# A change to a kernel

A Trainium2 kernel in raw Bass. Each change is traced through the code before it is run; then its result is given, and at the end why.

## The inputs

From the reference program:

~~~python
D_MODEL = 1024
BATCH = 1
SEQ = 512
DEPTH = 2
D_FF = 2816
EPS = 1e-6
FOURIER_GROUPS = 8
FOURIER_GROUP_DIM = 128
FOURIER_WIDTH = FOURIER_GROUPS * FOURIER_GROUP_DIM
DIL_PAIRS = ((128, 1), (512, 4), (2048, 16))
DIL_HEADS_PER_GROUP = 2
DIL_HEAD_DIM = 64
DIL_HEADS = DIL_HEADS_PER_GROUP * len(DIL_PAIRS)
DIL_WIDTH = DIL_HEADS * DIL_HEAD_DIM
DIL_OUT_WIDTH = DIL_HEADS_PER_GROUP * DIL_HEAD_DIM
DIFF_HEADS = 4
DIFF_HEAD_DIM = 64
DIFF_QK_WIDTH = DIFF_HEADS * 2 * DIFF_HEAD_DIM
DIFF_V_DIM = 2 * DIFF_HEAD_DIM
DIFF_V_WIDTH = DIFF_HEADS * DIFF_V_DIM
SUBLN_EPS = 1e-5
Q_BLOCK = 128
IN_WIDTH = FOURIER_WIDTH + 3 * DIL_WIDTH + 2 * DIFF_QK_WIDTH + DIFF_V_WIDTH
N_BRANCHES = 3
NUM_BUCKETS = 32
MAX_DISTANCE = 1024
N_BIAS_HEADS = DIL_HEADS + DIFF_HEADS
NEG_INF = -1e30
DEPTH_2 = 1
MEM_LEN = 256
ATTN_HEADS = 8
ATTN_KV_HEADS = 2
ATTN_HEAD_DIM = 64
ATTN_GROUP = ATTN_HEADS // ATTN_KV_HEADS
WINDOW = 128
ATTN_BLOCK = 128
ROPE_THETA = 10000.0
DN_HEADS = 4
def setup_inputs(seed=0):
    out = dict(first_inputs(seed))
    for name, value in second_inputs(seed + 1).items():
        if name != "x":
            out[name + "_2"] = value
    return out
def setup_inputs(seed=0):
    import zlib
    import numpy as np
    out = dict(_drawn_inputs(seed))
    spreads = {}
    factors = {'b_gate': 7.071,
     'g_dn_out_2': 4.432,
     'attn_sink_2': 8.0,
     'g_mix_post_2': 3.453,
     'g_cross_pre_2': 4.494,
     'g_mem_2': 2.917,
     'g_cross_post_2': 13.168,
     'g_ffn_pre_2': 11.047,
     'g_ffn_post_2': 22.847}
    for name, (base, spread) in spreads.items():
        noise = np.random.default_rng([zlib.crc32(name.encode()), seed]).standard_normal(out[name].shape)
        drawn = base * np.exp(spread * noise) if base else spread * noise
        out[name] = __import__('jax').numpy.asarray(drawn.astype(out[name].dtype))
    for name, factor in factors.items():
        out[name] = (out[name] * factor).astype(out[name].dtype)
    return out
~~~

## The kernel

This version passes the check below. Parts that the changes do not touch are left out, as marked.

~~~python
from contextlib import ExitStack, contextmanager
import numpy as np
import concourse.bass as bass
from concourse import mybir
F32 = mybir.dt.float32
F32R = mybir.dt.float32r
I32 = mybir.dt.int32
ALU = mybir.AluOpType
ACT = mybir.ActivationFunctionType
AX = mybir.AxisListType
ds = bass.ds
P = 128
S = 512
D = 1024
# ... lines 15 to 25 left out
class Count:
    def __init__(self, first, carrier=None):
        self.first = first
# ... lines 29 to 31 left out
    def now(self, key):
        value = self.n.get(key, self.first.get(key, 0))
        for reg, per in self.loops:
            if per.get(key, 0):
                value = reg * per[key] + value
        return value
    def up(self, key, by=1):
        self.n[key] = self.n.get(key, self.first.get(key, 0)) + by
        return by
    def next(self, key, by=1):
        self.up(key, by)
        return self.now(key)
    def take(self, key):
        value = self.now(key)
        self.up(key)
        return value
    @contextmanager
    def loop(self, eng, n, per):
        start = dict(self.n)
        if self.loops and self.carrier:
            eng.sem_inc(self.carrier, 1)
        with eng.Fori(0, n) as i:
            self.loops.append((i, per))
            yield i
            self.loops.pop()
        got = {k: v - start.get(k, self.first.get(k, 0)) for k, v in self.n.items()}
        got = {k: v for k, v in got.items() if v}
        assert got == {k: v for k, v in per.items() if v}, ("a loop's counts are", got, per)
        for k, v in got.items():
            self.n[k] += (n - 1) * v
# ... lines 62 to 76 left out
FREQ = P // 2
DFT_COLS = 2 * FREQ + 1 + 2 * HALF + EVEN
FOLDED = S // 2 + 2
FOURIER_JOBS = 106
# ... lines 81 to 84 left out
VEC_COLS = 1920
HEAD_OF = [6, 7, 8, 9, 0, 1, 2, 3, 4, 5]
KIND_OF = [0, 0, 0, 0, 1, 1, 2, 2, 3, 3]
# ... lines 88 to 94 stand in the diff
    },
    "act": {
# ... lines 97 to 109 stand in the diff
    n = np.abs(rel)
    far = np.floor(8 + np.log(np.maximum(n, 1) / 8) / np.log(1024 / 8) * 8).astype(int)
    return np.where(rel > 0, 16, 0) + np.where(n < 8, n, np.minimum(far, 15))
def constants():
# ... lines 114 to 122 left out
    signs = np.broadcast_to(1 - 2 * (j % 2), (P, EVEN))
# ... lines 124 to 138 left out
    rows = np.zeros((P, 8 * P))
# ... lines 140 to 150 left out
def mirrored_rows(w):
    groups = w.reshape(8, P, D)
# ... lines 153 to 157 left out
    for first in (0, 32, 64):
# ... lines 159 to 168 left out
def build(nc, jobs, x_in, small_in, mem_in, pos_in, vec_in, highest_in, lam_in, dft_in, eye_in,
          window_in, chunk_in, swap_in, rows8_in, out):
    NJ = jobs.shape[0]
    with ExitStack() as ctx:
# ... lines 173 to 180 left out
        u_hi = sb("u_hi", [P, KT, S], F32R)
# ... lines 182 to 184 left out
        T = sb("T", [P, 8, S])
        gr, sg, ur, hf, xsq, acc, std = (T[:, i] for i in range(7))
        rs = sb("rs", [P, S])
        ones = sb("ones", [P, P])
        pt = sb("pt", [P, 30, S])
        tab = sb("tab", [P, BIAS_COLS])
        eye = sb("eye", [P, P])
        stats = sb("stats", [P, 416])
# ... lines 193 to 199 stand in the diff
        ex = sb("ex", [P, 7, S])
        banks = ctx.enter_context(nc.psum_tensor("ps", [P, 8, S], F32))
        ps = [banks[:, i] for i in range(8)]
# ... lines 203 to 208 left out
        evac = [sem(f"evac{i}") for i in range(2)]
        mixed = [sem(f"mixed{i}") for i in range(2)]
        names = """loaded mixer_in tile_squared par_ready tab_full silu_done h_done
# ... lines 212 to 230 stand in the diff
        lane_names = """rows_in cross_full chunk_terms decay_done next_ready level_full turn_copied level_done
            gates_done values_ready keys_ready weights_ready query_out chunk_full y_copied outputs_done
# ... lines 233 to 236 left out
        FIRST |= {k: 1 for k in ("z_act", "vt_done", "sc_free", "tr_copied", "pv_copied",
                                 "ut_copied", "oT_done")}
        FIRST |= {"lo0": 2, "lo1": 2, "rope_done": 2, "rows_copied": 2}
        JOB = {f"{k}{s}": 1 for k in ("job", "evac") for s in range(2)}
        PJOB = {**JOB, "lo0": 2, "lo1": 2}
        AJOB = {**JOB, "raw0": 16, "raw1": 16, "slot0": 1, "slot1": 1, "half0": 1, "half1": 1}
        flat = pt[:, :, :].rearrange("p a n -> p (a n)")
        ident = eye[:, 0:P]
        QB, KB, VB, QC, KC, VC = 8, 11, 14, 17, 21, 25
# ... lines 246 to 249 left out
        SCORES = (2, 6)
# ... lines 251 to 258 left out
        middle, middle_highest = T[0:8, 5], T[0:8, 4, 192:288]
# ... lines 260 to 262 left out
        highest_w, highest_low_rows = m_hi[0:HIGHEST, 5:7], slice(32, 40)
        highest_u, highest_low_tokens = m_hi[0:HIGHEST, 4, 0:FOLDED], slice(64, 72)
        shares = pt[:, KB:KB + 3]
        nmax = stats[:, 0:24].rearrange("p (g t h) -> p g t h", g=3, t=4)
# ... lines 267 to 272 stand in the diff
        lamp = pt[0:64, 6, 0:4]
        subln = par[:, LAYER_COLS["subln"]:LAYER_COLS["subln"] + 1]
        def bias_of(i, first, n):
            start = BIAS_AT[i] + BIAS_N[i] - 1 - first
            return tab[:, start:start - n if start >= n else None:-1]
        def tokens(r, row):
            return row.rearrange("p (i c) -> p c i", c=4)[:, r]
        def natural(g, row):
            return row if g == 0 else row.rearrange("p (i c) -> p c i", c=4)
        def grouped(g, row):
            return row if g == 0 else row.rearrange("p (c i) -> p c i", c=4)
# ... lines 284 to 294 left out
        std_columns, rs_columns = stats[:, 392:396], stats[:, 396:400]
        rs_rows = ps[2]
        token_columns = ps[6]
# ... lines 298 to 329 left out
        def token_half(t):
            return slice(t * 256, t * 256 + 256)
        def half_bank(s, t):
# ... lines 333 to 338 stand in the diff
            i, j = f // 2, (f % 2) * 2 + t
            return pt[:, 24 + i, j * P:j * P + P]
# ... lines 341 to 348 left out
        CORNERS = (slice(0, 64), slice(64, 128))
# ... lines 350 to 457 left out
        def _(pool):
# ... lines 459 to 548 left out
            for l in range(LAYERS):
                first = (FOURIER_JOBS + l * PER["pe"]["job0"] * 2) // 2
# ... lines 551 to 585 left out
        def _(pe):
# ... lines 587 to 656 left out
            def job_of_tokens(s, t, hi, lo, bank, ready=None, stat=False, between=None):
                cs, out_half = token_half(t), ps[bank][:, token_half(t)]
                if t == 0:
                    pe.wait_ge(evac[s], c.take(f"evac{s}"))
                for k in range(KT):
                    if t == 0 and k in (0, KT // 2):
                        pe.wait_ge(lo_done[s], c.next(f"lo{s}"))
                    if ready:
                        pe.wait_ge(ready[0], ready[1] + KT * t + k + 1)
                    w = slice(k * P, k * P + P)
                    pe.matmul(out_half, w_hi[:, s, w], hi[:, k, cs], start=k == 0, stop=False)
                    pe.matmul(out_half, w_lo[:, s, w], hi[:, k, cs], start=False, stop=False)
                    last = pe.matmul(out_half, w_hi[:, s, w], lo[:, k, cs], start=False, stop=k == KT - 1)
                    if k == KT - 1:
                        if t:
                            last.then_inc(job_done[s], c.up(f"job{s}"))
                        elif not ready:
                            last.then_inc(tokens_full, 1)
                    elif t == 1 and k == KT // 2 - 1:
                        last.then_inc(job_half[s], 1)
                    if stat:
                        pe.wait_ge(tile_squared, c.next("tile_squared"))
                        mm = pe.matmul(ps[7][:, cs], ones[:, :], T[:, k, cs], start=k == 0, stop=k == KT - 1)
                        if t == 1 and k == KT - 1:
                            mm.then_inc(stat_done, c.up("stat"))
                    if between and between[0] == k:
                        between[1](between[2])
# ... lines 684 to 695 stand in the diff
                    pe.wait_ge(diag_done, c.next("diag"))
                    mm = pe.matmul(half_rows[t][:, r * P:r * P + P], ones[:, :], rs[:, r * P:r * P + P], start=True, stop=True)
                mm.then_inc(rs_full, c.up("rs_full"))
            def statistic(n=S):
                pe.wait_ge(acc_step, c.next("acc", 8))
                pe.matmul(ps[7][:, 0:n], ones[:, :], acc[:, 0:n], start=True, stop=True).then_inc(stat_done, c.up("stat"))
            def statistic_columns():
                pe.wait_ge(acc_step, c.next("acc", 8))
                for r in range(4):
                    mm = pe.matmul(ps[7][:, r:r + 1], acc[:, r * P:r * P + P], ones[:, 0:1], start=True, stop=True)
                mm.then_inc(stat_done, c.up("stat"))
            def rows_of_columns():
                for r in range(4):
                    pe.wait_ge(diag_done, c.next("diag"))
# ... lines 710 to 742 left out
            def fourier():
                def along_channels(j):
                    pe.wait_ge(z_act, c.take("z_act"))
                    for part in range(2):
                        for e in range(2):
                            at = (2 * part + e) * (FREQ + 1)
                            pe.matmul(ps[2][:, at:at + FREQ + 1], pt[:, 2 * j + e, part * P:part * P + P], dft_c, start=True, stop=True)
                    for part in range(2):
                        for e in range(2):
                            at = (2 * part + e) * FREQ
# ... lines 753 to 826 left out
            def dilated(g):
                v_tiles(g)
                v = pt[:, VB + g].rearrange("p (t n) -> p t n", t=4)
                for h in range(2):
                    free = c.take("sc_free")
# ... lines 832 to 849 left out
                    if h == 0:
                        pe.wait_ge(vt_done, c.now("vt_done"))
                    pe.wait_ge(pv_copied, c.take("pv_copied"))
# ... lines 853 to 860 left out
                    mm.then_inc(pv_full, c.up("pv_full"))
            def dense():
# ... lines 863 to 873 stand in the diff
                    mm.then_inc(sc_full, c.up("sc_full"))
                def transposes(u):
                    pe.wait_ge(prob_done, c.next("prob"))
                    pe.wait_ge(tr_copied, c.take("tr_copied"))
                    for k in range(4):
                        mm = pe.transpose(ps[4][:, k * P:k * P + P], T[:, 7, k * P:k * P + P], ident)
                    mm.then_inc(tr_full, c.up("tr_full"))
                def values(u):
                    pe.wait_ge(tr_copied, c.now("tr_copied"))
                    pe.wait_ge(pv_copied, c.take("pv_copied"))
# ... lines 884 to 899 left out
                for h in range(4):
# ... lines 901 to 903 left out
                    free = c.take("ut_copied")
# ... lines 905 to 1010 left out
            def window_attention():
# ... lines 1012 to 1019 left out
                def scores(u):
                    j, r = divmod(u, 4)
                    pe.wait_ge(sc_free, c.take("sc_free"))
                    lo, hi = max(r - 1, 0) * P, min(r + 2, 4) * P
# ... lines 1024 to 1067 left out
            def delta_net():
                free = c.now("ut_copied")
# ... lines 1070 to 1089 left out
                for d in range(2):
                    cs = tokens_of(d, 0)
                    g_bank, beta_bank = ((ps[2], ps[1]), (ps[4], ps[5]))[d]
                    for h in range(4):
                        row = rows8[:, (4 * d + h) * P:(4 * d + h) * P + P]
# ... lines 1095 to 1277 left out
            def update(d, s, m):
# ... lines 1279 to 1281 left out
                if m < 6:
                    for t in range(2):
                        for p in range(2):
                            for b in range(2):
                                rows, at = CORNERS[p], (2 * b + t) * 64
                                mm = pe.matmul(solve_banks[d][CORNERS[b], p, update_at + 64 * t:update_at + 64 * t + 64],
                                               xtc[rows, t * P + 64 * b:t * P + 64 * b + 64], ac[rows, at:at + 64], start=True, stop=True)
                else:
                    first, second = CORNERS[d], CORNERS[1 - d]
# ... lines 1291 to 1361 left out
        def _(act):
# ... lines 1363 to 1374 left out
            def pump(s):
                split(s, 0)
                split(s, 1)
# ... lines 1378 to 1390 left out
                act.activation(xsq[:, 0:n], tile(x, k, n), ACT.Square, scale=weight).then_inc(square_done, c.up("square"))
                act.activation(tile(u_hi, k, n), tile(x, k, n), ACT.Copy, scale=gain).then_inc(u_hi_done, c.up("u_hi"))
# ... lines 1393 to 1515 left out
            def dilated_out(g, h):
                hp = slice(64 * h, 64 * h + 64)
                act.wait_ge(pv_full, c.next("pv_full"))
                act.activation(natural(g, pt[hp, QB + g]), grouped(g, ps[5 + 2 * h][hp, :]), ACT.Copy).then_inc(pv_copied, c.up("pv_copied"))
            def dilated_row(i):
                g, rows = i % 3, rows_m if i < 3 else rows_z
                act.wait_ge(rows_full, c.next("rows_full"))
                act.activation(natural(g, rows[:, g]), grouped(g, ps[6 if i == 1 else 7][0:2, :]), ACT.Copy).then_inc(rows_copied, c.up("rows_copied"))
            def mix_exp():
                act.wait_ge(max_done, c.next("max"))
                act.activation(rows_m, rows_m, ACT.Exp).then_inc(mixw_exp, c.up("mixw"))
            def dense():
                def exps(u):
                    act.wait_ge(max_done, c.next("max"))
# ... lines 1530 to 1536 stand in the diff
                highest_along_tokens()
                exps(1)
                load_biases(range(3))
                c.up("m", 6)
                last_gate = c.next("evac1")
                c.up("job1")
                for u in range(16):
                    act.wait_ge(tr_full, c.next("tr_full"))
                    act.activation(T[:, 4 + u % 2], ps[4][:, :], ACT.Copy).then_inc(tr_copied, c.up("tr_copied"))
# ... lines 1546 to 1551 left out
                    if u == 14:
                        act.activation(stats[:, 80:81], eps[:, 1:2], ACT.Sqrt)
                    act.wait_ge(pv_full, c.next("pv_full"))
                    share = inverse_sums(u)[:, 0:1]
                    act.activation(pt[:, OC_OF[3 - u // 4], (u % 4) * P:(u % 4) * P + P], ps[5][:, 0:P], ACT.Copy, scale=share)
                    if u % 2:
# ... lines 1558 to 1560 left out
                        act.activation(odd_part, ps[5][:, HALF:S], ACT.Copy).then_inc(odd_copied, c.up("odd_copied"))
                    act.activation(T[:, 6, 0:P], ps[5][:, 0:P], ACT.Square, scale=share,
                                   accum_out=stats[:, 64 + u:65 + u]).then_inc(pv_copied, c.up("pv_copied"))
                    if u < 14:
                        mirrored_split(1 - u // 2 % 2, u % 2)
# ... lines 1566 to 1579 stand in the diff
                act.activation(pt[:, 7], pt[:, 7], ACT.Sigmoid, bias=bgate(0, 7)).then_inc(silu_done, c.up("silu"))
                act.wait_ge(evac[1], c.now("evac1"))
                upper(0, pt[:, MIX])
                for h in range(4):
                    act.wait_ge(ut_full, c.next("ut_full"))
                    act.activation(tile(m_hi, 1 + h), ps[7 - h % 2][:, :], ACT.Copy, scale=subln).then_inc(m_hi_done, c.up("m_hi"))
                    act.sem_inc(ut_copied, c.up("ut_copied"))
# ... lines 1587 to 1589 left out
                gate(ur, xsq, 1, ACT.Sigmoid, bgate(2, 0))
# ... lines 1591 to 1638 left out
            def step(ins):
                ins.then_inc(act_step, c.up("act"))
                act.wait_ge(act_step, c.now("act"))
            def column(at, k):
                return small[:, at + k:at + k + 1] if isinstance(k, int) else small[:, ds(k + at, 1)]
            def pairs(n):
                with c.loop(act, n, AJOB):
# ... lines 1646 to 1649 left out
            def squares(s, k):
                c.up(f"job{s}")
                act.wait_ge(evac[s], c.next(f"evac{s}"))
                act.activation(xsq, tile(pt, k), ACT.Square).then_inc(square_done, c.up("square"))
            def pairs_with_squares(at):
                with c.loop(act, 4, {**AJOB, "square": 2}) as i:
                    pump(1)
# ... lines 1657 to 1663 stand in the diff
                    squares(1, i * 2 + 1)
                    pump(0)
                    squares(0, i * 2 + 2)
                pump(1)
                squares(1, 5)
# ... lines 1669 to 1673 left out
            def squares_of_tokens(s, k, t):
                if t == 0:
                    act.wait_ge(tokens_kept, c.next("kept"))
# ... lines 1677 to 1683 stand in the diff
                act.activation(std_columns[:, cs], token_columns[:, cs], ACT.Sqrt, bias=eps[:, 0:1], scale=1.0 / D).then_inc(std_done, c.up("std"))
            def second():
                c.up("u", U_BEFORE)
                c.up("acc", ACC_BEFORE)
                act.dma_start(window, window_in).then_inc(tab2_in, 16)
                act.dma_start(swap, swap_in).then_inc(tab2_in, 16)
                act.dma_start(pos_i, bass.AP(pos_in.tensor, 0, [[0, P], [1, S]])).then_inc(tab2_in, 16)
                act.dma_start(rows8, rows8_in).then_inc(tab2_in, 16)
# ... lines 1692 to 1722 left out
                c.up("job0", 2)
                c.up("job1", 2)
# ... lines 1725 to 1729 left out
                deviation()
                pump(0)
                skip(0)
# ... lines 1733 to 1746 stand in the diff
                deviation_of_tokens(0)
                split(0, 1)
                squares_of_tokens(0, 14, 1)
# ... lines 1750 to 1770 left out
            def memory_values():
                act.wait_ge(job_done[1], c.now("job1"))
                for t in range(2):
                    for half in range(2):
                        out = pt[:, 24 + 2 * half:26 + 2 * half, :].rearrange("p i (m t n) -> p i m t n", m=2, t=2)[:, :, :, t]
                        ins = act.activation(out, value_bank(t, half)[:, :].rearrange("p (i m n) -> p i m n", i=2, m=2), ACT.Copy,
                                             scale=rs_mem_columns[:, t:t + 1])
                ins.then_inc(vm_done, 1)
            def window_attention():
# ... lines 1780 to 1783 left out
                def exps(u):
                    act.wait_ge(max_done, c.next("max"))
                    b, n = u % 2, window_keys(u % 4)
                    for m in range(2):
                        e = T[:, 2 * b + m, 0:n]
                        act.activation(e, e, ACT.Exp, scale=-1.0, bias=stats[:, 48 + 2 * b + m:49 + 2 * b + m],
                                       accum_out=stats[:, 52 + 2 * b + m:53 + 2 * b + m])
# ... lines 1791 to 1827 left out
            def delta_net():
# ... lines 1829 to 1844 left out
                def values(d, s):
                    ch = chunk_of(d, s)
                    act.wait_ge(chunk_full[d], output_count(s - 1))
                    for h in range(4):
                        ins = act.activation(four(VALUES[d])[:, h], pt[:, DV + h, tokens_of(d, s)], ACT.Copy,
                                             scale=bcol[:, ch, 4 * d + h:4 * d + h + 1])
                    ins.then_inc(values_ready[d], 1)
                def keys(d, s):
                    act.wait_ge(decay_done[d], decay_count(s))
                    act.wait_ge(chunk_full[d], state_count(s - 1))
                    for h in range(4):
                        ins = act.activation(four(KEYS[d])[:, h], ktok[:, h, tokens_of(d, s)], ACT.Copy,
                                             scale=decay_ends[d][s % 3][:, h:h + 1])
# ... lines 1858 to 1990 left out
            def cross():
# ... lines 1992 to 1995 left out
                        act.activation(tile(u_hi, 2 * h + f), ps[5 + f][:, :], ACT.Copy).then_inc(u_hi_done, c.up("u_hi"))
                for h in range(4):
                    pump(1)
                    for q2 in range(2):
                        act.wait_ge(max_done, c.next("max"))
                        for q in range(2):
                            ins = act.activation(T[:, 0, q * 256:q * 256 + 256], ps[2][:, q * 256:q * 256 + 256], ACT.Exp, scale=0.0625,
                                                 bias=stats[:, 48 + q:49 + q], accum_out=stats[:, 52 + q:53 + q])
# ... lines 2004 to 2049 left out
        def _(dve):
# ... lines 2051 to 2065 left out
            def step(ins):
                ins.then_inc(dve_step, c.up("dve"))
                dve.wait_ge(dve_step, c.now("dve"))
# ... lines 2069 to 2072 left out
                dve.tensor_tensor(acc[:, 0:n], acc[:, 0:n], xsq[:, 0:n], ALU.add).then_inc(acc_step, c.up("acc"))
# ... lines 2074 to 2141 left out
                        dve.tensor_copy(pt[:, VC + g - 1], ps[6][:, :]).then_inc(vt_done, c.up("vt_done"))
# ... lines 2143 to 2154 left out
                dve.tensor_copy(out[:, 2 * P:3 * P + 1:P], half[:, P:3 * P + 1:2 * P]).then_inc(folded, c.up("folded"))
# ... lines 2156 to 2174 left out
            def dilated(g):
# ... lines 2176 to 2178 left out
                dve.tensor_copy(pt[:, VB + g], ps[5][:, :]).then_inc(vt_done, c.up("vt_done"))
# ... lines 2180 to 2182 left out
                for h in range(2):
# ... lines 2184 to 2186 left out
                    if g == 0:
                        dve.memset(l[:, 0:64], -1e30)
                        dve.memset(l[:, 960:1024], -1e30)
                        for r in range(4):
                            lo, hi = (64 if r == 0 else 0), (192 if r == 3 else 256)
# ... lines 2192 to 2199 left out
                    dve.tensor_tensor(l4, l4, nmax[:, g, :, h:h + 1].broadcast_to([P, 4, n]), ALU.add).then_inc(max_done, c.up("max"))
                    of_job = lambda t: scaled_keys if KC <= t < VC else scaled
                    of_job(18 + 4 * g + 2 * h)(0, pt[:, 18 + 4 * g + 2 * h])
                    dve.wait_ge(exp_done, c.next("exp"))
                    dve.tensor_reduce(total[:, g, :, h], l4, AX.X, ALU.add).then_inc(total_done, c.up("total"))
                    dve.wait_ge(total_done, c.now("total"))
                    of_job(19 + 4 * g + 2 * h)(1, pt[:, 19 + 4 * g + 2 * h])
                    c.up("tr_full")
            def dilated_rows():
                c.up("rows", 3)
                dve.wait_ge(rows_copied, c.now("rows") + 2)
                least = pt[0:2, 29]
                step(dve.tensor_tensor(least, rows_m[:, 0], rows_m[:, 1], ALU.min))
# ... lines 2213 to 2219 stand in the diff
                    dve.wait_ge(mixw_exp, c.next("mixe"))
# ... lines 2221 to 2234 stand in the diff
                if i == 0:
                    dve.wait_ge(shares_in, c.next("shares", 32))
                if i in (0, 1, 3):
                    step(dve.tensor_tensor(dst, pt[:, QB + g], shares[:, g], ALU.mult))
                else:
                    step(dve.tensor_tensor(pt[:, MIX_PART if g == 1 else MIX], pt[:, MIX_PART], dst, ALU.add))
            def dense():
                def logits(u):
# ... lines 2243 to 2246 left out
                    dve.wait_ge(sc_full, c.next("sc_full"))
                    if u >= 2:
                        dve.wait_ge(prob_done, c.now("prob"))
                    dve.sem_inc(logits_ready, c.up("logits_ready"))
                    for m in range(2):
# ... lines 2252 to 2259 stand in the diff
                    if u:
                        dve.wait_ge(prob_done, c.now("prob"))
# ... lines 2262 to 2278 stand in the diff
                        unfolded_sums(u // 2 - 1)
                    elif u > 1:
# ... lines 2281 to 2294 stand in the diff
                dve.wait_ge(std_done, c.next("std"))
                step(dve.reciprocal(stats[:, 80:96], stats[:, 64:80]))
                step(dve.tensor_scalar(stats[:, 80:96], stats[:, 80:96], par[:, 50:51], None, ALU.mult))
                for h in range(4):
                    o = pt[:, OC_OF[h]].rearrange("p (t n) -> p t n", t=4)
                    dve.tensor_tensor(o, o, stats[:, 92 - 4 * h:96 - 4 * h, None].broadcast_to([P, 4, P]), ALU.mult).then_inc(oT_done, c.up("oT_done"))
# ... lines 2301 to 2362 left out
            def keep_tokens(s, t, dst, added):
                cs, kept_half = token_half(t), ps[half_bank(s, t)][:, token_half(t)]
                if t == 0:
                    dve.wait_ge(tokens_full, c.next("tokens"))
                else:
                    dve.wait_ge(job_done[s], c.next(f"job{s}"))
                if added:
                    ins = dve.tensor_tensor(dst[:, cs], dst[:, cs], kept_half, ALU.add)
                else:
                    ins = dve.tensor_copy(dst[:, cs], kept_half)
                if t == 0:
                    ins.then_inc(tokens_kept, c.up("kept"))
                else:
                    ins.then_inc(evac[s], c.up(f"evac{s}"))
            def add_token_squares(t):
                dve.wait_ge(square_done, c.next("square"))
                dve.wait_ge(acc_step, c.now("acc"))
                cs = token_half(t)
                dve.tensor_tensor(acc[:, cs], acc[:, cs], xsq[:, cs], ALU.add).then_inc(acc_step, c.up("acc"))
            def rms_of_tokens(t):
                dve.wait_ge(std_done, c.next("std"))
                step(dve.reciprocal(rs_columns[:, 2 * t:2 * t + 2], std_columns[:, 2 * t:2 * t + 2]))
# ... lines 2385 to 2393 stand in the diff
                dve.wait_ge(rs_full, c.next("rs_full"))
# ... lines 2395 to 2401 stand in the diff
                dve.tensor_tensor(acc, acc, xsq, ALU.add).then_inc(acc_step, c.up("acc"))
            def normed_term(k, at, gain):
                return dve.scalar_tensor_tensor(out=pt[:, k + at], in0=pt[:, k + at], scalar=column(TAIL[gain], k), in1=rs_rows[:, :],
                                                op0=ALU.mult, op1=ALU.mult).then_inc(term_done, c.up("term"))
            def normed_input(k):
                dve.scalar_tensor_tensor(out=tile(x, k), in0=tile(x, k), scalar=column(TAIL["g_final"], k), in1=rs_first[:, :],
                                         op0=ALU.mult, op1=ALU.mult).then_inc(x_done, c.up("x"))
# ... lines 2409 to 2449 left out
                        dve.tensor_copy(pt[:, AV], ps[6][:, :]).then_inc(vt_done, c.up("vt_done"))
# ... lines 2451 to 2538 left out
            def window_attention():
# ... lines 2540 to 2557 left out
                def shares(u):
# ... lines 2559 to 2588 left out
                def sums_of(chunks):
                    for ch in chunks:
                        cs = slice(ch * P, ch * P + P)
                        dve.tensor_tensor_scan(ahead[:, cs], ones[0:8, :], z[:, cs], 0.0, ALU.mult, ALU.add)
                        rev = slice(ch * P + P - 1, ch * P - 1 if ch else None, -1)
                        ins = dve.tensor_tensor_scan(back[:, rev], ones[0:8, :], z[:, rev], 0.0, ALU.mult, ALU.add)
                    step(ins)
# ... lines 2596 to 2629 left out
            def convolution(i):
# ... lines 2631 to 2635 left out
                for t in (0, 1, 3, 4):
                    to, frm = (slice(2 - t, S), slice(0, S - 2 + t)) if t < 2 else (slice(0, S + 2 - t), slice(t - 2, S))
# ... lines 2638 to 2759 left out
                    dve.tensor_tensor(o, o, stats[:, 16 + 4 * r:20 + 4 * r, None].broadcast_to([P, 4, P]), ALU.mult).then_inc(oT_done, c.up("oT_done"))
# ... lines 2761 to 2853 left out
                    dve.sem_inc(pv_copied, c.up("pv_copied"))
# ... lines 2855 to 2861 left out
                        dve.sem_inc(sc_free, c.up("sc_free"))
                        step(dve.reciprocal(share, stats[:, 52:54]))
                        p = T[:, 0].rearrange("p (q n) -> p q n", q=2)
                        dve.tensor_tensor(p, p, share[:, :, None].broadcast_to([P, 2, 256]), ALU.mult).then_inc(prob_done, c.up("prob"))
# ... lines 2866 to 2882 left out
                dve.tensor_tensor(acc, acc, first_square[:, k], ALU.add).then_inc(acc_step, c.up("acc"))
# ... lines 2884 to 2906 left out
    rows = []
    for kind, (at, size) in VEC.items():
# ... lines 2909 to 2980 left out
~~~

## The check

Each version is built for the chip and then run in the instruction-level simulator with its race detector on. The run must end, and the outputs must be finite and agree with the reference within bounds. A version can fail by a data race, a semaphore race, a deadlock, NaN or inf, wrong values, a read of memory that it has not written, or a refusal by the build. The simulator fills memory that was never written with NaN and refuses most reads of bytes that still belong to an earlier tile. The race detector takes semaphore waits and drains, with what follows from them, as order. Queue order serves between TensorE's matmuls and transposes, except in the row-tile case below; on another engine it does not order a compute instruction's write after an earlier compute instruction's read, whatever the distance. It also counts as data races, when nothing orders them, two engines on one PSUM bank and 32-partition quadrant, reads included; two matmuls from different row tiles of one tiling mode into one bank and quadrant; and two Pool instructions in which different Q7 cores both read or both write the same 16 partitions, the cores being counted from each operand's start partition. A wait on an engine's compute instruction covers its earlier compute instructions. Most reads of SBUF or PSUM bytes last written under another tensor's name are refused, padding included.

## Change 1, to the kernel above

~~~diff
--- before.py
+++ after.py
@@ -88,7 +88,7 @@
 PER = {
     "pe": {
         "u": 24, "lo0": 214, "evac0": 107, "acc": 24, "stat": 3, "job0": 107, "lo1": 214, "evac1": 107, "job1": 107, "m": 63,
-        "vt_done": 7, "vt_full": 7, "sc_free": 22, "sc_full": 22, "exp": 22, "tr_copied": 22, "tr_full": 22, "pv_copied": 22,
+        "vt_done": 7, "vt_full": 7, "sc_free": 6, "sc_full": 22, "exp": 22, "tr_copied": 22, "tr_full": 22, "pv_copied": 22,
         "pv_full": 22, "ut_copied": 4, "ut_full": 4, "total": 6, "rows_copied": 6, "rows_full": 6, "tab": 192, "z_act": 4,
         "z_full": 4, "pq": 5, "prob": 16, "oT_done": 4,
         "folded": 8, "middle": 1,
@@ -97,13 +97,13 @@
         "square": 24, "u_hi": 24, "raw0": 1712, "slot0": 107, "half0": 107, "raw1": 1712, "slot1": 107, "half1": 107, "stat": 3, "std": 4, "evac0": 107,
         "silu": 68, "job0": 107, "h": 53, "m_hi": 63, "job1": 107, "evac1": 107, "m": 63, "tab": 192, "max": 23, "exp": 22,
         "tr_full": 22, "tr_copied": 22, "pv_full": 22, "pv_copied": 22, "ut_full": 4, "ut_copied": 4, "rows_full": 6,
-        "rows_copied": 6, "z_full": 4, "z_act": 4, "pq": 5, "odd_copied": 8, "mixed0": 4, "mixed1": 4, "mixw": 1, "mixd": 1, "stored": 16, "shares": 32,
+        "rows_copied": 6, "z_full": 4, "z_act": 4, "pq": 5, "odd_copied": 8, "mixed0": 4, "mixed1": 4, "mixw": 1, "mixd": 2, "stored": 32, "shares": 32,
     },
     "dve": {
-        "dve": 93, "square": 24, "acc": 24, "u_hi": 24, "u": 24, "std": 4, "job0": 107, "evac0": 107, "job1": 107,
+        "dve": 90, "square": 24, "acc": 24, "u_hi": 24, "u": 24, "std": 4, "job0": 107, "evac0": 107, "job1": 107,
         "evac1": 107, "silu": 68, "h": 53, "m_hi": 63, "m": 63, "tab": 192, "vt_full": 7, "vt_done": 7, "sc_full": 22,
-        "sc_free": 22, "max": 23, "exp": 22, "total": 6, "tr_full": 22, "odd_copied": 8, "folded": 8, "middle": 1,
-        "rows": 6, "mixe": 1, "mixw": 1, "shares": 32, "prob": 16, "oT_done": 4, "pv_full": 22, "logits_ready": 16,
+        "sc_free": 6, "max": 23, "exp": 22, "total": 6, "tr_full": 22, "odd_copied": 8, "folded": 8, "middle": 1,
+        "rows": 6, "mixe": 1, "mixw": 2, "spread": 16, "shares": 32, "prob": 16, "oT_done": 4, "pv_full": 22, "logits_ready": 16,
     },
 }
 def bucket(rel):
@@ -193,7 +193,7 @@
         rs_mem = sb("rs_mem", [P, 256])
         rs_first = sb("rs_first", [P, S])
         rows_dram = nc.dram_tensor("rows_dram", (16, S), F32, kind="Internal").ap()
-        share_dram = nc.dram_tensor("share_dram", (2, 3 * S), F32, kind="Internal").ap()
+        share_dram = nc.dram_tensor("share_dram", (4, 2 * S), F32, kind="Internal").ap()
         small = sb("small", [P, NSMALL])
         par = sb("par", [P, LC])
         eps = sb("eps", [P, 3])
@@ -212,19 +212,19 @@
             m_hi_done m_ready square_done acc_step u_hi_done u_ready stat_done std_done dve_step act_step
             out_done z_full z_act folded middle_full middle_copied pq_full odd_copied vt_full vt_done
             sc_full sc_free max_done exp_done prob_done tr_full tr_copied pv_full pv_copied ut_full
-            ut_copied rows_full rows_copied mixw_exp mixw_done shares_stored shares_in oT_done total_done
+            ut_copied rows_full rows_copied mixw_exp mixw_done shares_stored shares_spread shares_in oT_done total_done
             x_done tab2_in rope_full rope_done conv_done conv_silu rows_step gain_squared angles_ready
             tables_ready tab3_in row_terms row_exps rows_stored pool_step vm_done diag_done rs_full
-            inner_loops logits_ready lam_done term_done x_added x_summed x_copied x_kept
+            inner_loops logits_ready lam_done last_squared term_done x_added x_summed x_copied x_kept
             key_squared key_sums bc_full bc_read columns_ready fill_full fill_copied mem_loaded
             input_squared input_added mem_squared mem_added query_norms tokens_full tokens_kept lam_in_done lam_full"""
         (loaded, mixer_in, tile_squared, par_ready, tab_full, silu_done, h_done,
          m_hi_done, m_ready, square_done, acc_step, u_hi_done, u_ready, stat_done, std_done, dve_step, act_step,
          out_done, z_full, z_act, folded, middle_full, middle_copied, pq_full, odd_copied, vt_full, vt_done,
          sc_full, sc_free, max_done, exp_done, prob_done, tr_full, tr_copied, pv_full, pv_copied, ut_full, ut_copied,
-         rows_full, rows_copied, mixw_exp, mixw_done, shares_stored, shares_in, oT_done, total_done, x_done, tab2_in,
+         rows_full, rows_copied, mixw_exp, mixw_done, shares_stored, shares_spread, shares_in, oT_done, total_done, x_done, tab2_in,
          rope_full, rope_done, conv_done, conv_silu, rows_step, gain_squared, angles_ready, tables_ready, tab3_in,
-         row_terms, row_exps, rows_stored, pool_step, vm_done, diag_done, rs_full, inner_loops, logits_ready, lam_done,
+         row_terms, row_exps, rows_stored, pool_step, vm_done, diag_done, rs_full, inner_loops, logits_ready, lam_done, last_squared,
          term_done, x_added, x_summed, x_copied, x_kept, key_squared, key_sums, bc_full, bc_read,
          columns_ready, fill_full, fill_copied, mem_loaded, input_squared, input_added, mem_squared, mem_added,
          query_norms, tokens_full, tokens_kept, lam_in_done, lam_full) = [sem(n) for n in names.split()]
@@ -267,6 +267,9 @@
         total = stats[:, 24:48].rearrange("p (g t h) -> p g t h", g=3, t=4)
         rows_m = flat[0:2, KB * S:(KB + 3) * S].rearrange("p (g n) -> p g n", g=3)
         rows_z = flat[0:2, VB * S:(VB + 3) * S].rearrange("p (g n) -> p g n", g=3)
+        rows_and_sum = flat[0:2, KB * S:(KB + 4) * S].rearrange("p (g n) -> p g n", g=4)
+        spread = pt[:, VB + 1, 0:32].rearrange("p (g n) -> p g n", g=4)
+        neg_lam = ps[5][:, P:P + 1]
         first_square = pt[:, 8:16]
         EARLY = 3
         lamv = pt[0:64, 5, 0:8]
@@ -333,6 +336,8 @@
             return s + 3 * t
         half_rows = [ps[2], ps[5]]
         HALF_TILES = [(k, t) for t in range(2) for k in range(KT)]
+        def share_rows(groups, first, parts, row, n):
+            return bass.AP(share_dram.tensor, first, [[row, parts], [2 * S, groups], [1, n]])
         def inverse_sums(u):
             return stats[:, 56 + 2 * (u % 3):58 + 2 * (u % 3)]
         def vm(f, t):
@@ -684,12 +689,15 @@
             def last_pair(hi, lo):
                 for s in range(2):
                     job_of_tokens(s, 0, hi, lo, half_bank(s, 0))
-                job_of_tokens(0, 1, hi, lo, half_bank(0, 1), between=(5, columns_of_tokens, 0))
-                job_of_tokens(1, 1, hi, lo, half_bank(1, 1), between=(4, rows_of_tokens, 0))
+                job_of_tokens(0, 1, hi, lo, half_bank(0, 1), between=(4, columns_of_tokens, 0))
+                job_of_tokens(1, 1, hi, lo, half_bank(1, 1), between=(2, rows_of_tokens, 0))
             def columns_of_tokens(t):
-                pe.wait_ge(acc_step, c.next("acc", 2 if t else 8))
+                pe.wait_ge(acc_step, c.next("acc", 1 if t else 7))
                 for r in (2 * t, 2 * t + 1):
-                    mm = pe.matmul(token_columns[:, r:r + 1], acc[:, r * P:r * P + P], ones[:, 0:1], start=True, stop=True)
+                    pe.matmul(token_columns[:, r:r + 1], acc[:, r * P:r * P + P], ones[:, 0:1], start=True, stop=False)
+                    if r % 2 == 0:
+                        pe.wait_ge(last_squared, c.next("last_squared"))
+                    mm = pe.matmul(token_columns[:, r:r + 1], xsq[:, r * P:r * P + P], ones[:, 0:1], start=False, stop=True)
                 mm.then_inc(stat_done, c.up("stat"))
             def rows_of_tokens(t):
                 for r in (2 * t, 2 * t + 1):
@@ -863,11 +871,12 @@
                 c.up("exp", 16)
                 def scores(u):
                     h, r = 3 - u // 4, u % 4
-                    free = c.take("sc_free")
-                    if u == 1:
+                    if u == 0:
+                        pe.wait_ge(sc_free, c.now("sc_free"))
+                    elif u == 1:
                         pe.wait_ge(rows_copied, c.now("rows_copied"))
                     else:
-                        pe.wait_ge(sc_free, free - (u > 0))
+                        pe.wait_ge(prob_done, c.now("prob") + 1)
                     for m in range(2):
                         hp = slice(64 * m, 64 * m + 64)
                         mm = pe.matmul(ps[SCORES[u % 2] + m][:, :], pt[hp, QC + h, r * P:r * P + P], pt[hp, KC + h], start=True, stop=True)
@@ -1530,7 +1539,8 @@
                     b = u % 2
                     for m in range(2):
                         e = T[:, 2 * b + m]
-                        ins = act.activation(e, e, ACT.Exp, scale=-1.0, bias=stats[:, 48 + 2 * b + m:49 + 2 * b + m],
+                        to = e if m else ps[SCORES[b]][:, :]
+                        ins = act.activation(to, e, ACT.Exp, scale=-1.0, bias=stats[:, 48 + 2 * b + m:49 + 2 * b + m],
                                              accum_out=stats[:, 52 + 2 * b + m:53 + 2 * b + m])
                     ins.then_inc(exp_done, c.up("exp"))
                 exps(0)
@@ -1566,14 +1576,19 @@
                     elif u == 14:
                         split(0, 0)
                     act.wait_ge(pv_copied, c.now("pv_copied"))
-                    if u == 10:
+                    if u == 0:
                         act.wait_ge(mixw_done, c.next("mixd"))
-                        act.dma_start(share_dram, rows_m.rearrange("p g n -> p (g n)")).then_inc(shares_stored, c.up("stored", 16))
-                    if u == 11:
+                        act.dma_start(share_rows(4, 0, 2, S, S), rows_and_sum).then_inc(shares_stored, c.up("stored", 16))
+                    if u == 1:
                         act.wait_ge(shares_stored, c.now("stored"))
-                        for h in range(2):
-                            act.dma_start(shares[64 * h:64 * h + 64].rearrange("p g n -> p (g n)"),
-                                          bass.AP(share_dram.tensor, h * 3 * S, [[0, 64], [1, 3 * S]])).then_inc(shares_in, c.up("shares", 16))
+                        act.dma_start(spread, share_rows(4, 0, P, 8, 8)).then_inc(shares_spread, 16)
+                    if u == 5:
+                        act.wait_ge(mixw_done, c.next("mixd"))
+                        act.dma_start(share_rows(3, 0, P, 8, 8), spread[:, 0:3]).then_inc(shares_stored, c.up("stored", 16))
+                    if u in (6, 7):
+                        h = u - 6
+                        act.wait_ge(shares_stored, c.now("stored"))
+                        act.dma_start(shares[64 * h:64 * h + 64], share_rows(3, h * S, 64, 0, S)).then_inc(shares_in, c.up("shares", 16))
                 act.activation(stats[:, 64:80], stats[:, 64:80], ACT.Sqrt, bias=eps[:, 1:2], scale=1.0 / P).then_inc(std_done, c.up("std"))
                 pump(1)
                 act.wait_ge(evac[1], last_gate)
@@ -1657,7 +1672,10 @@
                     squares(0, i * 2 + at)
                     pump(0)
                     squares(1, i * 2 + (at + 1))
+            def root_table():
+                act.activation(std_columns[:, 0:1], eps[:, 0:1], ACT.Sqrt)
             def last_squares():
+                root_table()
                 squares(0, 0)
                 with c.loop(act, 2, {**AJOB, "square": 2}) as i:
                     pump(1)
@@ -1677,7 +1695,11 @@
                 else:
                     c.up(f"job{s}")
                     act.wait_ge(evac[s], c.next(f"evac{s}"))
-                act.activation(xsq[:, token_half(t)], pt[:, k, token_half(t)], ACT.Square).then_inc(square_done, c.up("square"))
+                ins = act.activation(xsq[:, token_half(t)], pt[:, k, token_half(t)], ACT.Square)
+                if s == 0:
+                    ins.then_inc(square_done, c.up("square"))
+                else:
+                    ins.then_inc(last_squared, 1)
             def deviation_of_tokens(t):
                 act.wait_ge(stat_done, c.next("stat"))
                 cs = slice(2 * t, 2 * t + 2)
@@ -1733,14 +1755,18 @@
                 skip(1)
                 cross()
                 split(0, 1)
+                root_table()
                 squares(0, 8)
                 squares(1, 9)
-                with c.loop(act, 2, {**AJOB, "square": 2}) as i:
-                    pump(1)
-                    squares(0, i * 2 + 10)
-                    pump(0)
-                    squares(1, i * 2 + 11)
                 pump(1)
+                squares(0, 10)
+                pump(0)
+                squares(1, 11)
+                pump(1)
+                squares(0, 12)
+                pump(0)
+                pump(1)
+                squares(1, 13)
                 for s in range(2):
                     squares_of_tokens(s, 14 + s, 0)
                 split(0, 0)
@@ -2213,7 +2239,7 @@
                 step(dve.tensor_tensor(least, least, rows_m[:, 2], ALU.min))
                 dve.tensor_tensor(rows_m, pt[0:2, 29:30, :].broadcast_to([2, 3, S]), rows_m, ALU.subtract).then_inc(max_done, c.up("max"))
             def dilated_shares(part):
-                shared = pt[0:2, 29]
+                shared = rows_z[:, 0]
                 if part == 0:
                     c.up("rows", 3)
                     dve.wait_ge(rows_copied, c.now("rows") + 2)
@@ -2221,14 +2247,11 @@
                     step(dve.tensor_tensor(rows_z, rows_z, rows_m, ALU.mult))
                 elif part == 1:
                     step(dve.tensor_tensor(shared, rows_z[:, 0], rows_z[:, 1], ALU.add))
-                    step(dve.tensor_tensor(shared, shared, rows_z[:, 2], ALU.add))
-                elif part < 6:
-                    piece = slice((part - 2) * P, (part - 1) * P)
-                    step(dve.reciprocal(shared[:, piece], shared[:, piece]))
-                elif part == 6:
-                    dve.tensor_tensor(rows_m[:, 0:2], rows_m[:, 0:2], pt[0:2, 29:30, :].broadcast_to([2, 2, S]), ALU.mult)
+                    dve.tensor_tensor(shared, shared, rows_z[:, 2], ALU.add).then_inc(mixw_done, c.up("mixw"))
                 else:
-                    dve.tensor_tensor(rows_m[:, 2], rows_m[:, 2], shared, ALU.mult).then_inc(mixw_done, c.up("mixw"))
+                    dve.wait_ge(shares_spread, c.next("spread", 16))
+                    step(dve.reciprocal(spread[:, 3], spread[:, 3]))
+                    dve.tensor_tensor(spread[:, 0:3], spread[:, 0:3], spread[:, 3:4].broadcast_to([P, 3, 8]), ALU.mult).then_inc(mixw_done, c.up("mixw"))
             def mix_step(i):
                 g = (i + 1) // 2
                 dst = pt[:, MIX_PART + (g > 0)]
@@ -2252,8 +2275,6 @@
                         ins = dve.tensor_tensor_reduce(T[:, 2 * b + m], ps[SCORES[b] + m][:, :], bias_of(h, 384 - r * P, S), -1.0, 3e38,
                                                        ALU.add, ALU.min, stats[:, 48 + 2 * b + m:49 + 2 * b + m])
                     ins.then_inc(max_done, c.up("max"))
-                    dve.wait_ge(max_done, c.now("max"))
-                    dve.sem_inc(sc_free, c.up("sc_free"))
                 def probabilities(u):
                     b = u % 2
                     dve.wait_ge(exp_done, c.next("exp"))
@@ -2262,17 +2283,18 @@
                         dve.wait_ge(tr_full, c.next("tr_full"))
                     shares, ratio = inverse_sums(u), stats[:, 62:63]
                     step(dve.reciprocal(shares, stats[:, 52 + 2 * b:54 + 2 * b]))
-                    step(dve.scalar_tensor_tensor(out=ratio, in0=stats[:, 52 + 2 * b:53 + 2 * b], scalar=par[:, 49:50], in1=shares[:, 1:2],
+                    step(dve.scalar_tensor_tensor(out=ratio, in0=neg_lam, scalar=stats[:, 52 + 2 * b:53 + 2 * b], in1=shares[:, 1:2],
                                                   op0=ALU.mult, op1=ALU.mult))
-                    dve.scalar_tensor_tensor(out=T[:, 7], in0=T[:, 2 * b + 1], scalar=ratio, in1=T[:, 2 * b],
+                    dve.scalar_tensor_tensor(out=T[:, 7], in0=T[:, 2 * b + 1], scalar=ratio, in1=ps[SCORES[b]][:, :],
                                              op0=ALU.mult, op1=ALU.add).then_inc(prob_done, c.up("prob"))
                 logits(0)
                 logits(1)
+                dve.wait_ge(m_ready, c.now("m"))
+                step(dve.tensor_copy(neg_lam, par[:, 49:50]))
                 highest_along_tokens()
                 probabilities(0)
                 logits(2)
                 scaled(1, pt[:, 7])
-                share_part = {1: 2, 3: 3, 5: 4, 7: 5, 8: 6, 9: 7}
                 for u in range(1, 16):
                     probabilities(u)
                     if u % 2 == 0:
@@ -2281,14 +2303,10 @@
                         unfolded_gated(u // 2 - 1)
                     if u < 14:
                         logits(u + 2)
-                    if u in share_part:
-                        dilated_shares(share_part[u])
-                    if u == 13:
-                        mix_step(0)
-                        mix_step(1)
-                    if u == 15:
-                        for i in (2, 3, 4):
-                            mix_step(i)
+                    if u == 3:
+                        dilated_shares(2)
+                    if u in (9, 11, 13, 14, 15):
+                        mix_step((9, 11, 13, 14, 15).index(u))
                 c.up("tr_full")
                 unfolded_sums(7)
                 dve.sem_inc(h_done, c.up("h"))
@@ -2385,9 +2403,9 @@
                 for r in (2 * t, 2 * t + 1):
                     dve.tensor_scalar(rs[:, r * P:r * P + P], ident, rs_columns[:, r:r + 1], None, ALU.mult).then_inc(diag_done, c.up("diag"))
             def last_pair(at, added, gain):
-                for s in range(2):
-                    keep_tokens(s, 0, pt[:, at + 6 + s], added)
-                    add_token_squares(0)
+                keep_tokens(0, 0, pt[:, at + 6], added)
+                add_token_squares(0)
+                keep_tokens(1, 0, pt[:, at + 7], added)
                 rms_of_tokens(0)
                 keep_tokens(0, 1, pt[:, at + 6], added)
                 add_token_squares(1)
@@ -2395,7 +2413,6 @@
                 term_of_tokens(0, 0, at, gain)
                 keep_tokens(1, 1, pt[:, at + 7], added)
                 term_of_tokens(1, 0, at, gain)
-                add_token_squares(1)
             def add_squares():
                 dve.wait_ge(square_done, c.next("square"))
                 dve.wait_ge(acc_step, c.now("acc"))
~~~

### Trace

1. Hunks in order, with what each touches.
- PER: pe/dve `sc_free` 22→6, dve 93→90, `mixd` and `mixw` 1→2, `stored` 16→32, new `spread` 16.
- `share_dram` (2,3S)→(4,2S).
- New semaphores `shares_spread`, `last_squared`.
- New views `rows_and_sum`, `spread`, and `neg_lam = ps[5][:, P:P + 1]` in PSUM bank 5; helper `share_rows`.
- PE: `last_pair` positions moved; `columns_of_tokens` sums acc and xsq in ps[6].
- PE dense `scores` waits `prob_done` instead of `sc_free`.
- ACT `exps`: the m=0 result goes to PSUM bank 2 or 6.
- ACT share DMAs at u=0,1,5,6,7.
- ACT: `root_table`, `last_squared`, an unrolled squares loop.
- DVE: `dilated_shares` rewritten, `logits` loses its `sc_free`, the ratio reads `neg_lam`, mix steps move, `last_pair` loses an add.

2. Counts. DVE steps removed: the second `shared` add and four reciprocals, minus 5. Added: the `spread` reciprocal and the `neg_lam` copy, plus 2. 93-3=90. In the layer loop `sc_free` now rises only in `dilated`, 3 groups × 2 = 6, and `scores(0)` reads it with `now`. `mixw` has two increments, in parts 1 and 2. `stored` rises 16 at u=0 and 16 at u=5. All match.

3. Share path. `rows_and_sum` covers tiles KB..KB+3 = 11..14, and VB=14, so its group 3 is `rows_z[:, 0]`, which is `shared`. Does the DRAM layout agree? Store: offset p*512 + g*1024 + n. Spread load: p*8 + g*1024 + n; 128*8 = 1024. Final load: h*512 + g*1024 + n. The layouts agree, and the DRAM tensor is filled before it is read.

4. Share ordering. The u=1 load waits `shares_stored` 16. DVE at u=3 waits `shares_spread` 16. ACT at u=5 waits the second `mixw_done`, so the DRAM overwrite follows the completed read. At u=6 and u=7 ACT waits 32. `mix_step(0)` at u=9 waits 32 increments of `shares_in`. `spread` lies in tile 15, whose `rows_z[:, 1]` is consumed before the first `mixw_done`. This path closes.

5. Token columns. acc gets six full adds plus one token add before t=0, matching `c.next("acc", 7)`; t=1 adds one. Can ACT's second Square overwrite xsq while DVE still adds from it? For s=1, t=0 ACT waits the second `tokens_kept`, carried by `keep_tokens(1, 0, ...)`, which DVE issues after the add; a wait covers earlier instructions of that engine. For t=1 `evac[1]` does the same. In ps[6], each column opens with `start=True`, accumulates xsq and stops before the next column opens, so a later bit clear leaves its data alone. `last_squared` is waited once per call, at even r.

6. `root_table` writes one element of `std_columns`, rewritten later by ACT itself. The unrolled squares keep three `pump(1)` and two `pump(0)`, as the loop plus its tail did, and squares 10..13.

7. Score banks. `exps(u)` writes ps[2] or ps[6] after `max_done`, when DVE has read the scores. `probabilities(u)` reads them after `exp_done`. The next PE write is `scores(u+2)`. ACT may write fp32 to PSUM, and DVE takes one PSUM tensor input per instruction, so the operands are legal.

8. Which position does `c.now("prob") + 1` imply? DVE issues `probabilities(u)`, `logits(u+2)`, `probabilities(u+1)`. If `scores(u+2)` stood after `transposes(u)`, it would wait for prob(u+1), while DVE would wait for sc_full(u+2): a deadlock. Before `transposes(u)` it waits for prob(u), exactly what banks 2 and 6 need. The main PE loop is left out, but this is the natural position for that expression.

9. Who else uses bank 5 in this loop? ACT shows `act.activation(pt[:, OC_OF[...]...], ps[5][:, 0:P], ACT.Copy, scale=share)`, then the Square of `ps[5][:, 0:P]` with `pv_copied`, and on odd u a copy of `ps[5][:, HALF:S]`. Those values are PE's output, signalled by `pv_full`. Column 128 keeps its bytes because it lies outside 0:128 and 256:512. The bank is still shared. The Trainium skill's PSUM page says two different engines touching one bank and quadrant collide even at disjoint columns, reads against reads included.

10. What orders DVE's ratio read in `probabilities(u+1)` against ACT's bank 5 reads of iteration u-1? Take u=2, so DVE is in `probabilities(3)`.
- It waits `exp_done` of 3. `exps(0)` and `exps(1)` precede the loop, so `exps(3)` belongs to ACT iteration 1. The `u == 14` Sqrt preload sits before the bank reads, and the printed tail holds no exps, so `exps(3)` is issued before iteration 1's bank 5 reads and its completion does not cover them.
- It waits `tr_full` of 2. `transposes(2)` waits prob(2) and tr_copied take, which is copy 1, again before iteration 1's `pv_full` wait. PE takes `pv_copied` only in `values(2)`, after these transposes.
- Its own previous `prob_done` adds nothing from ACT.
- `unfolded_sums(0)` in DVE iteration 2 may wait `odd_copied` from ACT iteration 1. That is still before the Square of `ps[5][:, 0:P]`.
So no printed wait places the Square(1) before or after the ratio(3) read.

11. Is PE's write ordered? `values(u)` waits `tr_copied` `now`, which is copy u, and ACT cannot reach copy u+1 without `pv_full` of u, so `values(u)` must precede `transposes(u+1)`. DVE's ratio(u+1) starts after `tr_full` of u. PE's write of bank 5 starts after ACT's copy of the same transposes. Both follow tr_full(u), on two branches with no printed edge between them. An unseen `scores(u+3)` placed between `transposes(u)` and `values(u)` would hold PE back, and it would leave step 10 open.

12. Initial write: `step(dve.tensor_copy(neg_lam, par[:, 49:50]))` after `m_ready`. It precedes prob(0), hence values(0). The earlier users of bank 5 are partly in omitted lines, so this end stays undecided. It does initialise column 128.

13. Remaining places. `mix_step` at 9, 11, 13, 14, 15 runs 0..4 in order after the shares arrive. `uT` in ps[7] and ps[6] follows `transposes(15)`, which waited for the last prob, so DVE's read of bank 6 is over. Whether `highest_along_tokens` touches bank 2 or 6 is in left-out lines.

14. Weighing: DMA layout, counts, column accumulation and score-bank reuse close. The bank 5 scalar does not. It moved from SBUF `par` into a bank that PE writes and ACT reads each trip, and DVE's waits tie it to neither. No deadlock or wrong value precedes it. The forecast is a data race by PSUM bank conflict in the dense attention loop; the doubt is the left-out PE and ACT lines, which could hold a wait linking them.

Verdict before the run: it fails with a data race (chance of passing: 35 in 100).

### Result

The version failed with a data race.

~~~text
PsumBankConflict: PSUM bank conflict (core 0): DVE READ(ps) and the earlier PE WRITE(ps) both use PSUM bank 5, partitions 0-31, and nothing orders them: the earlier instruction is PE instruction #2705 and engine DVE is only synchronized with PE instructions through #2688.
Prior Instruction I-2682 :  PE Matmult out=[dt.float32@ps_set+2560:[[4096, 128], [1, 128]]] in=[dt.float32@pt_set+14720:[[15360, 128], [1, 128]], dt.float32@T_set+2432:[[4096, 128], [1, 128]]] start_tensor_calc=False stop_tensor_calc=True tile_size=(128, 128) tile_position=(0, 0)  update:S[pv_full]++1
Current Instruction I-13133 : DVE TensorScalarPtr wait:S[dve_step]>=R[DVE_tmp_13130] out=[dt.float32@stats_set+62:[[416, 128], [1, 1]]] in=[dt.float32@ps_set+2688:[[4096, 128], [1, 1]], dt.float32@stats_set+54:[[416, 128], [1, 1]], dt.float32@stats_set+59:[[416, 128], [1, 1]]] op0=AluOpType.mult reverse0=False op1=AluOpType.mult reverse1=False apply_transpose=False is_tensor_scalar_addr=False is_scalar_tensor_tensor=True is_tensor_tensor_scan=False negate_second_output=False  update:S[dve_step]++1
~~~

## Trying a fix

Steps 9 to 11 found it; step 11 names this pair. PE's `pv_full` matmul writes `ps_set+2560`, bank 5 columns 0:128; DVE's ratio reads `neg_lam` at `ps_set+2688`, column 128. Needs PE #2705, has #2688. The constant needs SBUF: `par` already holds it, without another wait per trip.

~~~diff
--- before.py
+++ after.py
@@ -101,5 +101,5 @@
     },
     "dve": {
-        "dve": 90, "square": 24, "acc": 24, "u_hi": 24, "u": 24, "std": 4, "job0": 107, "evac0": 107, "job1": 107,
+        "dve": 89, "square": 24, "acc": 24, "u_hi": 24, "u": 24, "std": 4, "job0": 107, "evac0": 107, "job1": 107,
         "evac1": 107, "silu": 68, "h": 53, "m_hi": 63, "m": 63, "tab": 192, "vt_full": 7, "vt_done": 7, "sc_full": 22,
         "sc_free": 6, "max": 23, "exp": 22, "total": 6, "tr_full": 22, "odd_copied": 8, "folded": 8, "middle": 1,
@@ -270,5 +270,5 @@
         rows_and_sum = flat[0:2, KB * S:(KB + 4) * S].rearrange("p (g n) -> p g n", g=4)
         spread = pt[:, VB + 1, 0:32].rearrange("p (g n) -> p g n", g=4)
-        neg_lam = ps[5][:, P:P + 1]
+        neg_lam = par[:, 49:50]
         first_square = pt[:, 8:16]
         EARLY = 3
@@ -2291,5 +2291,4 @@
                 logits(1)
                 dve.wait_ge(m_ready, c.now("m"))
-                step(dve.tensor_copy(neg_lam, par[:, 49:50]))
                 highest_along_tokens()
                 probabilities(0)
~~~

The ratio then reads only SBUF, so DVE no longer touches bank 5 through `neg_lam`, and the product is unchanged. Dropping the copy removes one `step` per layer, so `dve` is 93 - 5 + 1 = 89, which the loop's assert tests. The `m_ready` wait stays and adds only order. The score banks keep their `prob_done` order. The remaining doubt is a second fault, in `last_pair` or the share path, that this race hid. Chance of passing: 84 in 100.

The patched version passed the check.

The run confirms that, with `neg_lam` a view of `par` in SBUF, no fault remains in the check; `dve` at 89 fits, and the patched version was not run on a chip. The patch cures the fault. It gives up only the scalar's place in PSUM. The kept `m_ready` wait came in with the dropped copy, and no printed line now shows a need for it.

## Why change 1 failed

The deciding rule comes from the stated check and from the Trainium skill's PSUM page: two engines on one bank and 32-partition quadrant conflict, even at disjoint columns, unless something orders them. Before the change the ratio took its scalar from `par[:, 49:50]` in SBUF, so it met no PSUM bank at all.

On trn2 an overlap raises `PSUM_COLLISION` and can give DVE wrong data, so a run on the chip can be harmed too (not run).

The trace in hindsight. The forecast was right. Step 11 decided it: the ratio and the `values(u)` write "follow tr_full(u), on two branches with no printed edge between them". The count 93-3=90 in step 2 and the DRAM strides in step 3 recount correctly. Step 1 is wrong that DVE's `last_pair` "loses an add": the diff takes out two of its four `add_token_squares` calls, one for each token half, and the counts in step 5 fit the two that are left. Step 10's second conflict, ACT's Square against the ratio, is not named by the message; in the patched version the ratio does not read bank 5, so it is gone there. Step 10's claim that `exps(3)` belongs to ACT iteration 1 rested on left-out lines, as did step 8's position for `scores`, step 9's 256 for `HALF`, and part of step 13. The result settles that no left-out wait ordered the PE and DVE pair. Step 12's doubt about earlier users of bank 5 was not settled by the failing run's message, and the patched version has no such write.

To carry over. When a per-partition constant moves from SBUF into spare columns of a PSUM bank, check its write and every later read of it against each other engine's accesses to that whole bank and quadrant, and find what orders each pair, since disjoint columns give no protection.
